# Two transformer layers with feed-forwards and four gated mixing branches

A Trainium2 kernel in raw Bass, and a series of changes to it. Each change is traced through the code, then its result is given.

The kernel loops over two layers, and each layer streams 108 weight units through a ring of three `raw` slots. The sync engine loads a unit, the scalar engine copies it to `whi`, the vector engine subtracts to get `wlo`, and the tensor engine multiplies; `raw0` to `raw2`, `hi_ready`, `lo_ready` and `unit_used` order these steps. Around the units, the scalar engine evaluates activations and moves PSUM results, the vector engine does masking, softmax statistics, convolution taps and gating, and Pool computes reciprocal roots, gains and residual sums. Named events, counted per layer through `ev.wait`, order most other hand-overs between engines, among them uses of the eight PSUM banks.

## The inputs

The reference program's inputs, by name, type and shape:

~~~text
x: float32 [1, 256, 1024]
p: float32 [2, 1, 256, 256]
ffn1_norm_pre: float32 [2, 1024]
ffn1_w_gu: float32 [2, 1024, 5632]
ffn1_w_down: float32 [2, 2816, 1024]
ffn1_norm_post: float32 [2, 1024]
mix_norm_pre: float32 [2, 1024]
w_in: float32 [2, 1024, 6916]
b_forget: float32 [2, 4]
b_gate: float32 [2, 4096]
conv_short: float32 [2, 3, 256]
conv_dw: float32 [2, 31, 256]
conv_dw_bias: float32 [2, 256]
conv_ln_gain: float32 [2, 256]
conv_ln_bias: float32 [2, 256]
attn_sinks: float32 [2, 8]
rel_bias: float32 [32, 8]
w_br_a: float32 [2, 256, 1024]
w_br_b: float32 [2, 256, 1024]
w_br_c: float32 [2, 256, 1024]
w_br_d: float32 [2, 512, 1024]
w_o: float32 [2, 1024, 1024]
mix_norm_post: float32 [2, 1024]
ffn2_norm_pre: float32 [2, 1024]
ffn2_w_gu: float32 [2, 1024, 5632]
ffn2_w_down: float32 [2, 2816, 1024]
ffn2_norm_post: float32 [2, 1024]
ple_norm_gate: float32 [2, 1024]
w_ple_gate: float32 [2, 1024, 1024]
w_ple: float32 [2, 256, 1024]
ple_norm_post: float32 [2, 1024]
~~~

## The kernel

This version passes the check below. Parts that the changes do not touch are left out, as marked.

~~~python
import math
from contextlib import ExitStack
import numpy as np
import concourse.bass as bass
from concourse import mybir
F32 = mybir.dt.float32
F32R = mybir.dt.float32r
ALU = mybir.AluOpType
ACT = mybir.ActivationFunctionType
AX = mybir.AxisListType
D = 1024
SEQ = 256
DEPTH = 2
DFF = 2816
TOK = SEQ // 128
KT = D // 128
HD = 64
AH, DH, DG = 4, 8, 4
CW = 256
KC, KS = 31, 3
EPS = 1e-6
NEG = -1e30
BUCKETS, MAXDIST, WINDOW = 32, 128, 128
QSCALE = HD ** -0.5
C_QA, C_KA, C_VA, C_F = 0, 256, 512, 768
C_BG, C_CG, C_XB = 772, 1028, 1284
C_CA, C_CB = 1540, 1796
C_QD, C_KD, C_VD = 2052, 2564, 2692
HEAD_COLS = 2820
HEAD_CHUNKS = 6
N_IN = HEAD_COLS + 4 * D
UNIT = 2048
NCH = DFF // 256
FFN_UNITS = 3 * NCH
U_FFN1 = 0
U_HEAD = U_FFN1 + FFN_UNITS
U_GATE1 = U_HEAD + 2 * HEAD_CHUNKS
U_BR_B = U_GATE1 + 8
U_BR_A = U_BR_B + 1
U_GATE2 = U_BR_A + 1
U_BR_D = U_GATE2 + 8
U_BR_C = U_BR_D + 2
U_WO = U_BR_C + 1
U_FFN2 = U_WO + 4
U_PLE = U_FFN2 + FFN_UNITS
U_PGATE = U_PLE + 1
UNITS = U_PGATE + 4
RING = 3
assert UNITS % RING == 0
UNIT_INCS = 32
GATE_ORDER = [1, 0, 3, 2]
# ... lines 52 to 56 left out
PIECES = ["A0", "A1", "D0", "D1a", "D1b"]
ROUNDS = {"A0": 1, "A1": 2, "D0": 2, "D1a": 2, "D1b": 2}
NORMS = [3, 0, 4, 8, 1, 5, 2, 6, 7]
def gate_chunk(u):
    for first, g in ((U_GATE1, 0), (U_GATE2, 4)):
        if first <= u < first + 8 and (u - first) % 2:
            return g + (u - first) // 2
    return None
# ... lines 65 to 100 left out
class Events:
    def __init__(self, nc, stack):
        self.nc, self.stack, self.sems, self.places = nc, stack, {}, event_families()
    def sem(self, name):
        name = self.places[name][0] if name in self.places else name
        if name not in self.sems:
            self.sems[name] = self.stack.enter_context(self.nc.semaphore(name))
        return self.sems[name]
    def wait(self, eng, name, L, L1):
        eng.wait_ge(self.sem(name), self.count(eng, name, L, L1))
# ... lines 111 to 115 left out
def build(nc, A, out):
    stack = ExitStack()
    with stack:
        ev = Events(nc, stack)
        sem = ev.sem
        def sb(name, shape, dt=F32):
            return stack.enter_context(nc.sbuf_tensor(name, shape, dt))
# ... lines 123 to 138 left out
        S = sb("S", [128, 2, 1024])
        PT = sb("PT", [128, 8, 128])
# ... lines 141 to 167 left out
        relscr = nc.dram_tensor("rel_scratch", (DH, 128, 512), F32, kind="Internal").ap()
        ps = stack.enter_context(nc.psum_tensor("ps", [128, 8, 512], F32))
        def ms(s, t): return st[:, 2 * s + t:2 * s + t + 1]
        def rs(s, t): return st[:, 32 + 2 * s + t:33 + 2 * s + t]
        def ve(s, t): return st[:, 144 + t:145 + t]
        N_PRE = {0: 3, 1: 4, 3: 5, 4: 6}
        N_PLE = 7
        N_LN = 8
# ... lines 176 to 178 left out
        PIECE = {
# ... lines 180 to 185 left out
        def s_view(p):
            c = PIECE[p]
            n = len(c["heads"])
            return S[:, c["buf"], 0:n * c["nk"] * 128].rearrange("p (h k) -> p h k", h=n)
# ... lines 190 to 196 left out
        PB = [0, 4]
        GB = [6, 2]
        def lnx(t): return proj[:, t, C_CA:C_CA + CW]
        def lnj(t): return proj[:, t, C_CB:C_CB + CW]
# ... lines 201 to 206 left out
        def two(bank, k=2):
            return ps[:, bank, :].rearrange("p (k n) -> p k n", k=k)
        def wide(bank):
            return ps[:, bank:bank + 2, :].rearrange("p a b -> p (a b)")
        Y = {1: 0, 0: 2, 2: 0, 3: 4}
        MERGE_W = {0: "w_br_a", 1: "w_br_b", 2: "w_br_c", 3: "w_br_d"}
        TB = {0: [[2, 3], [2, 3]], 1: [[2, 3], [2, 3]], 2: [[0, 1], [2, 3]], 3: [[4, 5], [4, 5]], 4: [[2, 3], [2, 3]]}
        FB = {0: 4, 1: 4, 2: 4}
        FB[1] = 0
        def gate_bias(eng, L, g):
            c0 = GATE_ORDER[g // 2] * D + (g % 2) * 512
            for c in (256, 0):
                src = A["b_gate"][bass.ds(L, 1), c0 + c:c0 + c + 256]
                eng.dma_start(gbias[:, g % 2, c:c + 256], src.to_broadcast([128, 256]))\
                   .then_inc(sem(f"gbias{g % 2}"), 16)
        block = stack.enter_context(nc.Block())
        @block.sync
        def _(sp):
            def bc(dst, src, name):
                return sp.dma_start(dst, src.to_broadcast([128, dst.shape[-1]])).then_inc(sem(name), 16)
            for t in range(TOK):
                sp.dma_start(h[:, t, :], A["x"][0, t * 128:(t + 1) * 128, :]).then_inc(sem("x_in"), 16)
            with nc.allow_non_contiguous_dma(reason="32 x 8 table, once"):
                sp.dma_start(relT[:, :], A["rel_bias"].rearrange("b h -> h b")).then_inc(sem("rel_in"), 16)
            with sp.Fori(0, DEPTH) as L:
                L1 = sp.snap(L + 1)
                U0 = sp.snap(L * UNITS)
                def free(u, base=None):
                    sp.wait_ge(sem("lo_ready"), (U0 if base is None else base) + (u + 1))
                def load(u, d0, s0, d1, s1, base=None):
                    free(u, base)
                    sp.dma_start(d0, s0).then_inc(sem(f"raw{u % RING}"), 16)
                    sp.dma_start(d1, s1).then_inc(sem(f"raw{u % RING}"), 16)
                def slot(u, k):
                    return raw[:, u % RING, :].rearrange("p (k n) -> p k n", k=k)
                def cols(u, w, r0, c0, n=512):
                    v = slot(u, 4)
                    load(u, v[:, 0:2, 0:n], w[L, r0:r0 + 256, c0:c0 + n].rearrange("(k p) n -> p k n", p=128),
                         v[:, 2:4, 0:n], w[L, r0 + 256:r0 + 512, c0:c0 + n].rearrange("(k p) n -> p k n", p=128))
                def rows(u, w, r0):
                    v = slot(u, 2)
                    load(u, v[:, 0, :], w[L, r0:r0 + 128, :], v[:, 1, :], w[L, r0 + 128:r0 + 256, :])
# ... lines 249 to 255 left out
                def down(u, w, r0, base=None):
                    v = slot(u, 2)
                    load(u, v[:, 0, :], w[L, bass.ds(r0, 128), :], v[:, 1, :], w[L, bass.ds(r0 + 128, 128), :], base)
                def ffn(b, f, extra):
                    wg, wd = A[f"ffn{f}_w_gu"], A[f"ffn{f}_w_down"]
                    gate_up(b, wg, 0, 0)
                    extra(0)
                    gate_up(b + 1, wg, 1, 0)
                    gate_up(b + 2, wg, 0, 256)
                    gate_up(b + 3, wg, 1, 256)
                    extra(1)
                    down(b + 4, wd, 0)
                    with sp.Fori(2, NCH) as j:
                        Uj = sp.snap(U0 + j * 3)
                        c0 = sp.snap(j * 256)
                        r0 = sp.snap(j * 256 - 256)
                        gate_up(b - 1, wg, 0, c0, Uj)
                        gate_up(b, wg, 1, c0, Uj)
                        down(b + 1, wd, r0, Uj)
                    down(b + FFN_UNITS - 1, wd, DFF - 256)
                def small(dst, src):
                    sp.dma_start(dst, src).then_inc(sem("small"), 16)
                def extra1(i):
                    if i == 0:
                        bc(gpre[:, :], A["ffn1_norm_pre"][bass.ds(L, 1), :], "gpre0")
                        return
                    bc(gpost[:, :], A["ffn1_norm_post"][bass.ds(L, 1), :], "gpost0")
                    sp.wait_ge(sem("relscr"), 16)
                    sp.dma_start(bandD[:, :, :], bass.AP(relscr.tensor, 127, [[511, 128], [128 * 512, DH], [1, SEQ]]))\
                      .then_inc(sem("band"), 16)
                    small(cwrow[0:KC, :], A["conv_dw"][L, :, :])
                    small(cwrow[KC:KC + KS, :], A["conv_short"][L, :, :])
# ... lines 288 to 291 left out
                    small(snk[:, :], A["attn_sinks"][bass.ds(L, 1), :].to_broadcast([128, DH]))
                    ev.wait(sp, "hg0_11", L, L1)
                    bc(gpre[:, :], A["mix_norm_pre"][bass.ds(L, 1), :], "gpre1")
                ffn(U_FFN1, 1, extra1)
                for c in range(HEAD_CHUNKS):
                    n = min(512, HEAD_COLS - 512 * c)
                    cols(U_HEAD + 2 * c, A["w_in"], 0, 512 * c, n)
                    cols(U_HEAD + 2 * c + 1, A["w_in"], 512, 512 * c, n)
                    if c == 2:
                        ev.wait(sp, "h0_1", L, L1)
                        bc(gpost[:, :], A["mix_norm_post"][bass.ds(L, 1), :], "gpost1")
                        ev.wait(sp, "hg1_11", L, L1)
                        bc(gpre[:, :], A["ffn2_norm_pre"][bass.ds(L, 1), :], "gpre3")
                        gate_bias(sp, L, 0)
                        gate_bias(sp, L, 1)
                for g in range(8):
                    u = (U_GATE1 if g < 4 else U_GATE2 - 8) + 2 * g
                    c0 = HEAD_COLS + GATE_ORDER[g // 2] * D + (g % 2) * 512
                    cols(u, A["w_in"], 0, c0)
                    cols(u + 1, A["w_in"], 512, c0)
                    if g == 3:
                        rows(U_BR_B, A["w_br_b"], 0)
                        rows(U_BR_A, A["w_br_a"], 0)
                rows(U_BR_D, A["w_br_d"], 0)
                rows(U_BR_D + 1, A["w_br_d"], 256)
                rows(U_BR_C, A["w_br_c"], 0)
                for i in range(4):
                    rows(U_WO + i, A["w_o"], 256 * i)
                def extra2(i):
                    if i == 1:
                        ev.wait(sp, "h1_1", L, L1)
                        bc(gpost[:, :], A["ffn2_norm_post"][bass.ds(L, 1), :], "gpost2")
                        ev.wait(sp, "hg3_11", L, L1)
                        bc(gpre[:, :], A["ple_norm_gate"][bass.ds(L, 1), :], "gpre4")
                        sp.dma_start(pin, A["p"][L, 0, :, :].rearrange("(t p) n -> p t n", p=128))\
                          .then_inc(sem("p_in"), 16)
                ffn(U_FFN2, 2, extra2)
                rows(U_PLE, A["w_ple"], 0)
                for i in range(4):
                    rows(U_PGATE + i, A["w_ple_gate"], 256 * i)
                ev.wait(sp, "h2_1", L, L1)
                bc(gpost[:, :], A["ple_norm_post"][bass.ds(L, 1), :], "gpost3")
            for t in range(TOK):
                sp.wait_ge(sem(f"h3_{t}"), DEPTH + 1)
                sp.dma_start(out[0, t * 128:(t + 1) * 128, :], h[:, t, :]).then_inc(sem("out"), 16)
            sp.wait_ge(sem("out"), 16 * TOK)
        @block.scalar
        def _(act):
            with act.Fori(0, DEPTH) as L:
# ... lines 341 to 344 left out
                def after(name):
                    ev.wait(act, name, L, L1)
                def used(u):
                    act.wait_ge(sem("unit_used"), U0 + (u + 1 + RING))
                def hi(u, n=512):
                    act.wait_ge(sem(f"raw{u % RING}"), R0 + UNIT_INCS * (u // RING + 1))
                    act.wait_ge(sem("unit_used"), U0 + (u + 1))
                    s, d = (v[:, u % RING, :].rearrange("p (k n) -> p k n", k=4)[:, :, 0:n] for v in (raw, whi))
                    act.activation(d, s, ACT.Copy).then_inc(sem("hi_ready"), 1)
                def hi_j(u, Uj, Rj):
                    act.wait_ge(sem(f"raw{u % RING}"), Rj + UNIT_INCS * (u // RING + 1))
                    act.wait_ge(sem("unit_used"), Uj + (u + 1))
                    act.activation(whi[:, u % RING, :], raw[:, u % RING, :], ACT.Copy).then_inc(sem("hi_ready"), 1)
                def mean_square(dst, src, width, junk, name):
                    act.activation(junk, src, ACT.Square, scale=width ** -0.5, accum_out=dst)\
                       .then_inc(sem(name), 1)
                def copy(dst, src, wait, name, scale=1.0):
                    after(wait)
                    act.activation(dst, src, ACT.Copy, scale=scale).then_inc(sem(name), 1)
                def transposed(e, t):
                    for half in range(2):
                        copy(xhi[:, 4 * half:4 * half + 4, t * 128:(t + 1) * 128], two(TB[e][t][half], 4),
                             f"xt{e}_{t}{half}", f"xhi{e}_{t}{half}")
                def pre_stats(e, t, hname):
                    after(f"{hname}_{t}")
                    mean_square(ms(N_PRE[e], t), h[:, t, :], D, gates[:, t, 0:D], f"ms{N_PRE[e]}_{t}")
                def boundary(s, e, nxt):
                    after(f"f{s}_0")
                    mean_square(ms(s, 0), wide(FB[s]), D, hg[:, 0, :], f"ms{s}_0")
                    hi(nxt + 1)
                    transposed(e, 0)
                    used(nxt - 1)
                    mean_square(ms(s, 1), wide(FB[s] + 2), D, hg[:, 1, :], f"ms{s}_1")
                    for t in range(TOK):
                        after(f"n{s}_{t}")
                        act.activation(tmp[:, t, :], wide(FB[s] + 2 * t), ACT.Copy, scale=rs(s, t))\
                           .then_inc(sem(f"tm{s}_{t}"), 1)
                    transposed(e, 1)
                    pre_stats(e, 0, f"h{s}")
                    hi(nxt + 2)
                    pre_stats(e, 1, f"h{s}")
                def ffn(b, f, e):
                    def gate(tok, j, u=None, Uj=None):
                        if tok == 0:
                            act.wait_ge(sem(f"gu{f}"), j)
                        else:
                            act.wait_ge(sem("unit_used"), (U0 if Uj is None else Uj) + (u + 1 + RING))
                        act.activation(silu[:, tok, :], ps[:, tok, 0:256], ACT.Silu,
                                       scale=rs(N_PRE[e], tok)).then_inc(sem(f"silu{f}_{tok}"), 1)
                    def hidden(j, buf):
                        act.wait_ge(sem(f"ht{f}"), j)
                        act.activation(yhi[:, 2 * buf:2 * buf + 2, :], two(2), ACT.Copy).then_inc(sem(f"hthi{f}"), 1)
                    hi(b + 3)
                    for t in range(TOK):
# ... lines 399 to 412 left out
                        hi_j(b + 2, Uj, Rj)
                        for t in range(TOK):
                            gate(t, Hj + 1, b, Uj)
                        hi_j(b + 3, Uj, Rj)
                        hi_j(b + 4, Uj, Rj)
                    hidden(H0 + NCH - 1, 0)
                    hi(b + 32)
                    for t in range(TOK):
                        gate(t, H0 + NCH, b + 30)
                    hi(b + 33)
                    hidden(H0 + NCH, 1)
                def exps(p):
                    c = PIECE[p]
                    v = s_view(p)
                    n = len(c["heads"])
                    after(f"nm_{p}")
                    for i in range(n):
                        ins = act.activation(v[:, i, :], v[:, i, :], ACT.Exp, bias=mx(p)[:, i:i + 1],
                                             accum_out=sums(p)[:, i:i + 1])
                    ins.then_inc(sem(f"ex_{p}"), 1)
                    if p[0] == "D":
                        act.activation(sexp[:, c["buf"], 0:n], sexp[:, c["buf"], 0:n], ACT.Exp)\
                           .then_inc(sem(f"sx_{p}"), 1)
                def probs_t(p, r):
                    n = min(4, len(PIECE[p]["heads"]) * PIECE[p]["nk"] - 4 * r)
                    copy(PT[:, 4 * r:4 * r + n, :], two(PIECE[p]["pt"][r], 4)[:, 0:n, :], f"tp_{p}_{r}", f"te_{p}_{r}")
                def y_hi(p):
                    y0, n, q = yslice(p)
                    copy(yhi[:, y0:y0 + n, q:q + 128],
                         ps[:, PIECE[p]["pv"], 0:n * 128].rearrange("p (k n) -> p k n", k=n), f"pv_{p}", f"yh_{p}")
                def queries(bank, h0, name):
                    v = two(bank)
                    act.activation(qz[0:64, h0:h0 + 4:2, :], v[0:64], ACT.Copy, scale=QSCALE)
                    act.activation(qz[64:128, h0 + 1:h0 + 4:2, :], v[64:128], ACT.Copy, scale=QSCALE)\
                       .then_inc(sem(name), 1)
                def sigmoid_gates(first_chunk, i):
                    act.wait_ge(sem("gate_pre"), act.snap(L * 16) + (2 * first_chunk + 4))
                    act.activation(gates[:, :, (i % 2) * D:(i % 2 + 1) * D], gates[:, :, (i % 2) * D:(i % 2 + 1) * D],
                                   ACT.Sigmoid).then_inc(sem(f"sig{i}"), 1)
                hi(0)
                hi(1)
                for t in range(TOK):
                    transposed(0, t)
                for t in range(TOK):
                    pre_stats(0, t, "h3")
                hi(2)
                ffn(U_FFN1, 1, 0)
                boundary(0, 1, U_HEAD)
                for u in range(U_HEAD, U_WO + 4):
                    if U_HEAD < u < U_WO + 3:
                        hi(u + 2, HEAD_COLS - 5 * 512 if u + 2 in (U_GATE1 - 2, U_GATE1 - 1) else 512)
                    if U_HEAD <= u < U_GATE1 and (u - U_HEAD) % 2:
                        c = (u - U_HEAD) // 2
                        n = min(512, HEAD_COLS - 512 * c)
                        for t in range(TOK):
                            after(f"rs{N_PRE[1]}_{t}")
                            after(f"head{c}") if t == 0 else used(u)
                            act.activation(proj[:, t, 512 * c:512 * c + n], ps[:, 2 * (c % 2) + t, 0:n],
                                           ACT.Copy, scale=rs(N_PRE[1], t)).then_inc(sem(f"proj{c}_{t}"), 1)
                    g = gate_chunk(u - 2)
                    if g is not None and g < 6:
# ... lines 474 to 477 left out
                        act.activation(zt[:, 1], zt[:, 0], ACT.Abs).then_inc(sem("zabs"), 1)
                        after("zabs")
                        act.activation(zt[:, 1], zt[:, 1], ACT.Exp, scale=-1.0).then_inc(sem("zexp"), 1)
                        after("zexp")
                        act.activation(zt[:, 1], zt[:, 1], ACT.Ln, bias=1.0).then_inc(sem("zln"), 1)
                    if u == 39:
                        after("tA")
                        queries(4, 0, "qA")
                        copy(kz[:, :, :], two(5), "tA", "kA")
                    if u == 42:
                        exps("A0")
                    if u == 43:
                        exps("A1")
                    if u == 44:
                        probs_t("A0", 0)
                    if u == 45:
                        y_hi("A0")
                        probs_t("A1", 0)
                        probs_t("A1", 1)
                    if u == 46:
                        y_hi("A1")
                        for t in range(TOK):
# ... lines 500 to 511 left out
                    if u == 48:
                        after("tD")
                        queries(6, 0, "qD0")
                        queries(7, 4, "qD1")
                    if u == 49:
                        copy(kz[:, :, :], two(4), "tDk", "kD")
                        copy(gpad[:, :, KC - 1:], two(5), "tC", "gT")
                    if u == 50:
                        copy(yhi[:, Y[1]:Y[1] + 2, :], acc[:, :, :], "yb", "ybh")
                    if u == 51:
                        exps("D0")
                    if u == 52:
                        probs_t("D0", 0)
                        probs_t("D0", 1)
                        for i in range(2):
                            sigmoid_gates(2 * i, i)
                    if u == 53:
                        y_hi("D0")
                    if u == 57:
                        exps("D1a")
                    if u == 58:
                        exps("D1b")
                    if u == 59:
                        probs_t("D1a", 0)
                        probs_t("D1a", 1)
                    if u == 60:
                        y_hi("D1a")
                    if u == 61:
                        probs_t("D1b", 0)
                        probs_t("D1b", 1)
                    if u == 62:
                        y_hi("D1b")
                        for t in range(TOK):
                            after(f"xc{t}")
                            mean_square(ms(N_LN, t), lnx(t), CW, lnj(t), f"ms{N_LN}_{t}")
                        for i in range(2):
                            sigmoid_gates(4 + 2 * i, 2 + i)
                    if u == 63:
                        after("lny")
                        act.activation(lnj2, lnx2, ACT.Sigmoid).then_inc(sem("lnsig"), 1)
                    if u == 64:
                        copy(yhi[:, Y[2]:Y[2] + 2, :], two(7), "t6", "ych")
                    if u == 65:
                        for t in range(TOK):
                            transposed(2, t)
                boundary(1, 3, U_FFN2)
# ... lines 558 to 566 left out
                for t in range(TOK):
                    after(f"rs{N_PRE[4]}_{t}")
                    after("gd") if t == 0 else used(UNITS - 1)
                    act.activation(gates[:, t, D:2 * D], wide(GB[t]), ACT.Sigmoid,
                                   scale=rs(N_PRE[4], t)).then_inc(sem(f"pg_{t}"), 1)
        @block.vector
        def _(dve):
            dve.memset(st[:, 0:40], 0.0).then_inc(sem("lo_ready"), RING)
            dve.memset(st[:, 40:80], 0.0).then_inc(sem("unit_used"), RING)
            dve.memset(st[:, 80:160], 0.0)
            dve.memset(lf[:, :, :, :], 0.0).then_inc(sem("lf0"), 1)
# ... lines 578 to 581 left out
            with dve.Fori(0, DEPTH) as L:
# ... lines 583 to 586 left out
                def after(name):
                    ev.wait(dve, name, L, L1)
                def used(u):
                    dve.wait_ge(sem("unit_used"), U0 + (u + 1 + RING))
                def lo(u, n=512, Uj=None):
                    dve.wait_ge(sem("hi_ready"), (U0 if Uj is None else Uj) + (u + 1))
                    d, a, b = (v[:, u % RING, :].rearrange("p (k n) -> p k n", k=4)[:, :, 0:n]
                               for v in (wlo, raw, whi))
                    dve.tensor_tensor(d, a, b, ALU.subtract).then_inc(sem("lo_ready"), 1)
                def minus(dst, a, b, wait, name):
                    after(wait)
                    dve.tensor_tensor(dst, a, b, ALU.subtract).then_inc(sem(name), 1)
                def transposed(e, t):
                    for half in range(2):
                        k, q = slice(4 * half, 4 * half + 4), slice(t * 128, (t + 1) * 128)
                        minus(xlo[:, k, q], two(TB[e][t][half], 4), xhi[:, k, q],
                              f"xhi{e}_{t}{half}", f"xlo{e}_{t}{half}")
                def premult(e, t, hname):
                    dve.wait_ge(sem(f"gpre{e}"), L16)
                    after(f"{hname}_{t}")
                    for half in range(2):
                        c = slice(512 * half, 512 * half + 512)
                        dve.tensor_tensor(hg[:, t, c], h[:, t, c], gpre[:, c], ALU.mult)\
                           .then_inc(sem(f"hg{e}_{t}{half}"), 1)
                def boundary(s, e, nxt):
                    for t in range(TOK):
                        after(f"gg{s}")
                        after(f"rs{s}_{t}")
                        dve.scalar_tensor_tensor(out=hg[:, t, :], in0=wide(FB[s] + 2 * t), scalar=rs(s, t),
                                                 in1=gpre[:, :], op0=ALU.mult, op1=ALU.mult)\
                           .then_inc(sem(f"n{s}_{t}"), 1)
                        after(f"n{s}_{t}")
                        for half in range(2):
                            c = slice(512 * half, 512 * half + 512)
                            dve.tensor_tensor(hg[:, t, c], hg[:, t, c], hpre[:, t, c], ALU.add)\
                               .then_inc(sem(f"hg{e}_{t}{half}"), 1)
                        transposed(e, t)
                        lo(nxt + 1 + t)
                def ffn(b, f, e):
                    def act_up(tok, j):
                        dve.wait_ge(sem(f"silu{f}_{tok}"), j)
                        dve.scalar_tensor_tensor(out=hact[:, tok, :], in0=ps[:, tok, 256:512],
                                                 scalar=rs(N_PRE[e], tok), in1=silu[:, tok, :],
                                                 op0=ALU.mult, op1=ALU.mult).then_inc(sem(f"hact{f}_{tok}"), 1)
                    def hidden(j, buf):
                        dve.wait_ge(sem(f"hthi{f}"), j)
                        dve.tensor_tensor(ylo[:, 2 * buf:2 * buf + 2, :], two(2), yhi[:, 2 * buf:2 * buf + 2, :],
                                          ALU.subtract).then_inc(sem(f"htlo{f}"), 1)
                    lo(b + 3)
                    for t in range(TOK):
                        act_up(t, H0 + 1)
                    lo(b + 4)
                    hidden(H0 + 1, 0)
                    lo(b + 5)
                    for t in range(TOK):
                        act_up(t, H0 + 2)
                    lo(b + 6)
                    lo(b + 7)
                    with dve.Fori(2, NCH - 1) as j:
                        Hj = dve.snap(H0 + j)
                        Uj = dve.snap(U0 + j * 3)
                        hidden(Hj, 0)
                        lo(b + 2, Uj=Uj)
                        for t in range(TOK):
                            act_up(t, Hj + 1)
                        lo(b + 3, Uj=Uj)
                        lo(b + 4, Uj=Uj)
                    hidden(H0 + NCH - 1, 0)
                    lo(b + 32)
                    for t in range(TOK):
                        act_up(t, H0 + NCH)
                    lo(b + 33)
                    hidden(H0 + NCH, 1)
                def softmax_in(p):
                    c = PIECE[p]
                    n, nk, v = len(c["heads"]), c["nk"], s_view(p)
                    after(f"sc_{p}")
                    if p[0] == "A":
                        m = maskA[:, SEQ - 128 * nk:].unsqueeze(1).to_broadcast([128, n, 128 * nk])
                    else:
                        m = bandD[:, c["heads"][0]:c["heads"][0] + n, SEQ - 128 * nk:]
                    dve.tensor_tensor(v, ps_view(p), m, ALU.add).then_inc(sem(f"sm_{p}"), 1)
                    after(f"sm_{p}")
                    dve.tensor_reduce(sums(p)[:, 0:n], v, AX.X, ALU.max).then_inc(sem(f"ma_{p}"), 1)
                    after(f"ma_{p}")
                    if p[0] == "A":
                        dve.tensor_scalar(mx(p)[:, 0:n], sums(p)[:, 0:n], -1.0, None, ALU.mult)\
                           .then_inc(sem(f"nm_{p}"), 1)
                        return
                    sk = snk[:, c["heads"][0]:c["heads"][0] + n]
                    dve.tensor_tensor(sums(p)[:, 0:n], sums(p)[:, 0:n], sk, ALU.max).then_inc(sem(f"mb_{p}"), 1)
                    after(f"mb_{p}")
                    dve.tensor_tensor(sexp[:, c["buf"], 0:n], sk, sums(p)[:, 0:n], ALU.subtract)
                    dve.tensor_scalar(mx(p)[:, 0:n], sums(p)[:, 0:n], -1.0, None, ALU.mult)\
                       .then_inc(sem(f"nm_{p}"), 1)
                def softmax_out(p):
                    c = PIECE[p]
                    n = len(c["heads"])
                    if p[0] == "D":
                        after(f"sx_{p}")
                        dve.tensor_tensor(sums(p)[:, 0:n], sums(p)[:, 0:n], sexp[:, c["buf"], 0:n], ALU.add)\
                           .then_inc(sem(f"sa_{p}"), 1)
                        after(f"sa_{p}")
                    else:
                        after(f"ex_{p}")
                    dve.reciprocal(sums(p)[:, 0:n], sums(p)[:, 0:n]).then_inc(sem(f"rc_{p}"), 1)
                def y_lo(p):
                    y0, n, q = yslice(p)
                    minus(ylo[:, y0:y0 + n, q:q + 128],
                          ps[:, PIECE[p]["pv"], 0:n * 128].rearrange("p (k n) -> p k n", k=n),
                          yhi[:, y0:y0 + n, q:q + 128], f"yh_{p}", f"yl_{p}")
# ... lines 698 to 704 left out
                                ins = dve.tensor_scalar(acc[:, c, :], x, w, None, ALU.mult)
                        else:
                            dve.wait_ge(sem(f"{name}{c}"), base + k)
                            ins = dve.scalar_tensor_tensor(out=acc[:, c, :], in0=x, scalar=w, in1=acc[:, c, :],
                                                           op0=ALU.mult, op1=ALU.add)
                        ins.then_inc(sem(f"{name}{c}"), 1)
                def branch(i, u, gate_slot, bank):
                    after(f"sig{i}")
                    for q in range(4):
                        after(f"br{i}_{q}") if q < 3 else used(u)
                        t, n = q // 2, q % 2
                        g = gates[:, t, gate_slot * D + n * 512:gate_slot * D + n * 512 + 512]
                        m = hg[:, t, n * 512:n * 512 + 512]
                        dve.tensor_tensor(m if i == 0 else g, ps[:, bank + q, :], g, ALU.mult)\
                           .then_inc(sem(f"gb{i}_{q}"), 1)
                        if i == 3:
                            after(f"add2_{q}")
                            after(f"gb{i}_{q}")
                            dve.tensor_tensor(m, m, g, ALU.add).then_inc(sem(f"merged_{q}"), 1)
                premult(0, 0, "h3")
                premult(0, 1, "h3")
                lo(0)
                transposed(0, 0)
                lo(1)
                transposed(0, 1)
                lo(2)
                ffn(U_FFN1, 1, 0)
                boundary(0, 1, U_HEAD)
                C0 = dve.snap(L * KC)
                B0 = dve.snap(L * KS)
                dve.wait_ge(sem("small"), dve.snap(L * (16 * 7)) + 16 * 7)
                for u in range(U_HEAD, U_WO + 4):
                    if U_HEAD < u < U_WO + 3:
                        lo(u + 2, HEAD_COLS - 5 * 512 if u + 2 in (U_GATE1 - 2, U_GATE1 - 1) else 512)
                    g = gate_chunk(u)
                    if g is not None:
                        dve.wait_ge(sem(f"gbias{g % 2}"), dve.snap(L * 128) + 32 * (g // 2 + 1))
                        if g == 6:
                            after("add1_3")
                        for t in range(TOK):
                            after(f"gate{g}") if t == 0 else used(u)
                            dve.scalar_tensor_tensor(
                                out=gates[:, t, (g % 4) * 512:(g % 4) * 512 + 512], in0=ps[:, 2 * (g % 2) + t, :],
                                scalar=rs(N_PRE[1], t), in1=gbias[:, g % 2, :],
                                op0=ALU.mult, op1=ALU.add).then_inc(sem("gate_pre"), 1)
                    if u == 37:
                        for t in range(TOK):
# ... lines 752 to 767 left out
                            ins = dve.tensor_scalar(decL[:, hh, :], ps[:, 6, SEQ:], cstc[:, 1:2],
                                                    cstc[:, 2 + hh:3 + hh], ALU.add, ALU.mult)
                        ins.then_inc(sem("dec"), 1)
                        after("tcw")
                        dve.tensor_copy(cwT[:, :, :], ps[:, 7, 0:70].rearrange("p (k n) -> p k n", k=2))\
                           .then_inc(sem("cw"), 1)
                    if u == 42:
                        softmax_in("A0")
                        softmax_in("A1")
                    if u == 43:
                        softmax_out("A0")
                        softmax_out("A1")
                    if u == 45:
                        y_lo("A0")
                    if u == 46:
                        y_lo("A1")
                    if u == 48:
                        after("uT")
                        after("cw")
                        dve.memset(upad[:, :, 0:KS - 1], 0.0).then_inc(sem("pad0"), 1)
                        after("pad0")
                        for k in range(KS):
                            tap(k, upad, KC, B0, "cb", False)
                        after("bgT")
                        for c in range(2):
                            dve.wait_ge(sem(f"cb{c}"), B0 + KS)
                        dve.tensor_tensor(acc[:, :, :], acc[:, :, :], bgT[:, :, :], ALU.mult).then_inc(sem("yb"), 1)
                    if u == 50:
                        minus(ylo[:, Y[1]:Y[1] + 2, :], acc[:, :, :], yhi[:, Y[1]:Y[1] + 2, :], "ybh", "ybl")
                        dve.wait_ge(sem("band"), L16)
                        softmax_in("D0")
                    if u == 51:
                        softmax_out("D0")
                        after("gT")
                        dve.memset(gpad[:, :, 0:KC - 1], 0.0).then_inc(sem("pad1"), 1)
                        after("ybl")
                        after("pad1")
                    if 51 <= u < 61:
                        k0 = 3 * (u - 51)
                        for k in range(k0, KC if u == 60 else k0 + 3):
                            tap(k, gpad, 0, C0, "cc", True)
                    if u == 53:
# ... lines 810 to 822 left out
                    if u == 62:
                        y_lo("D1b")
                        after("t5")
                        dve.tensor_reduce(st[:, 146:148], two(6), AX.X, ALU.add).then_inc(sem("lnsum"), 1)
                        after("lnsum")
                        dve.tensor_scalar(st[:, 148:150], st[:, 146:148], -1.0 / CW, None, ALU.mult)\
                           .then_inc(sem("lnmean"), 1)
                        after("lnmean")
                        for t in range(TOK):
                            dve.tensor_scalar(lnx(t), two(6)[:, t, :], st[:, 148 + t:149 + t], None, ALU.add)\
                               .then_inc(sem(f"xc{t}"), 1)
                        for t in range(TOK):
                            after(f"rs{N_LN}_{t}")
                            dve.scalar_tensor_tensor(out=lnx(t), in0=lnx(t), scalar=rs(N_LN, t), in1=lnp[:, 0, :],
                                                     op0=ALU.mult, op1=ALU.mult).then_inc(sem(f"lng{t}"), 1)
                    if u == 64:
                        minus(ylo[:, Y[2]:Y[2] + 2, :], two(7), yhi[:, Y[2]:Y[2] + 2, :], "ych", "ycl")
# ... lines 840 to 848 left out
                for u in range(U_PGATE + 2, UNITS):
                    lo(u)
                dve.wait_ge(sem("gpost3"), L16)
                for t in range(TOK):
                    after(f"rs{N_PLE}_{t}")
# ... lines 854 to 863 left out
        def _(pool):
# ... lines 865 to 902 left out
            with pool.Fori(0, DEPTH) as L:
                L1 = pool.snap(L + 1)
                L16 = pool.snap(L * 16 + 16)
                def after(name):
                    ev.wait(pool, name, L, L1)
                def root(s, ts=range(TOK)):
                    for t in ts:
                        after(f"ms{s}_{t}")
                        pool.tensor_tensor(ve(s, t), ms(s, t), epsc[:, 0:1], ALU.add).then_inc(sem(f"ve{s}_{t}"), 1)
                        after(f"ve{s}_{t}")
                        pool.tensor_tensor(rs(s, t), ve(s, t), epsc[:, 4:5], ALU.pow).then_inc(sem(f"rs{s}_{t}"), 1)
                def tt(dst, a, b, op, name):
                    pool.tensor_tensor(dst, a, b, op).then_inc(sem(name), 1)
                def gains(s, e):
                    if s == 1:
                        after("merged_3")
                    pool.wait_ge(sem(f"gpre{e}"), L16)
                    for t in range(TOK):
                        tt(hpre[:, t, :], h[:, t, :], gpre[:, :], ALU.mult, f"hp{s}_{t}")
                    pool.wait_ge(sem(f"gpost{s}"), L16)
                    if s != 1:
                        tt(gpost[:, :], gpost[:, :], epsc[:, 8:9].to_broadcast([128, D]), ALU.mult, f"gh{s}")
                        after(f"gh{s}")
                    after(f"hp{s}_1")
                    tt(gpre[:, :], gpre[:, :], gpost[:, :], ALU.mult, f"gg{s}")
                def residual(s, e):
                    def scale(t):
                        after(f"tm{s}_{t}")
                        tt(tmp[:, t, :], tmp[:, t, :], gpost[:, :], ALU.mult, f"tg{s}_{t}")
                    def add(t):
                        after(f"tg{s}_{t}")
                        tt(h[:, t, :], h[:, t, :], tmp[:, t, :], ALU.add, f"h{s}_{t}")
                    root(s)
                    scale(0)
                    add(0)
                    scale(1)
                    root(N_PRE[e], [0])
                    add(1)
                    root(N_PRE[e], [1])
                def normalise(p):
                    after(f"rc_{p}")
                    v = s_view(p)
                    n, w = len(PIECE[p]["heads"]), 128 * PIECE[p]["nk"]
                    tt(v, v, sums(p)[:, 0:n].unsqueeze(2).to_broadcast([128, n, w]), ALU.mult, f"pn_{p}")
                def add_branch(i, gate_slot):
                    for q in range(4):
                        after(f"gb{i}_{q}")
# ... lines 950 to 981 left out
        def _(pe):
            with pe.Fori(0, DEPTH) as L:
# ... lines 984 to 987 left out
                def after(name):
                    ev.wait(pe, name, L, L1)
                def split(u, Uj=None):
                    pe.wait_ge(sem("lo_ready"), (U0 if Uj is None else Uj) + (u + 1 + RING))
# ... lines 992 to 1055 left out
                    def hidden(j):
                        for t in range(TOK):
                            pe.wait_ge(sem(f"hact{f}_{t}"), j)
                        for k in range(2):
                            for t in range(TOK):
                                ins = transpose(two(2)[:, k, t * 128:(t + 1) * 128], hact[:, t, 128 * k:128 * k + 128])
                        ins.then_inc(sem(f"ht{f}"), 1)
                    def down(u, t, buf, first, last, ks=range(2)):
                        return unit_rows(u, yhi, ylo, 2 * buf, t, 4 + 2 * t, first, last, ks=ks)
# ... lines 1065 to 1123 left out
                def probs_t(p, r, wait):
                    c = PIECE[p]
                    after(f"pn_{p}")
                    if wait:
                        after(wait)
                    blocks = [(i, k) for i in range(len(c["heads"])) for k in range(c["nk"])][4 * r:4 * r + 4]
                    for n, (i, k) in enumerate(blocks):
                        ins = transpose(two(c["pt"][r], 4)[:, n, :], s_view(p)[:, i, 128 * k:128 * k + 128])
                    ins.then_inc(sem(f"tp_{p}_{r}"), 1)
# ... lines 1133 to 1346 left out
INPUTS = ["x", "p", "ffn1_norm_pre", "ffn1_w_gu", "ffn1_w_down", "ffn1_norm_post", "mix_norm_pre", "w_in",
# ... lines 1348 to 1351 left out
def kernel(**inputs):
# ... lines 1353 to 1356 left out
    for name in INPUTS:
        a = np.ascontiguousarray(inputs[name])
        arrays[f"in_{name}"] = a
        aps[name] = nc.dram_tensor(f"in_{name}", a.shape, mybir.dt.from_np(a.dtype), kind="ExternalInput").ap()
    out = nc.dram_tensor("out_0", (1, SEQ, D), F32, kind="ExternalOutput").ap()
# ... lines 1362 to 1365 left out
~~~

## The check

Each version is built for the chip and then run in the instruction-level simulator with its race detector on. The run must end, and the outputs must be finite and agree with the reference within bounds. A version can fail by a data race (a PSUM bank conflict among them), a semaphore race, a deadlock, NaN or inf, wrong values, a read of memory that it has not written, or a refusal by the build. The simulator fills memory that was never written with NaN and refuses most reads of bytes that still belong to an earlier tile.

## Change 1, to the kernel above

~~~diff
--- before.py
+++ after.py
@@ -419,8 +419,8 @@
                     hi(b + 32)
                     for t in range(TOK):
                         gate(t, H0 + NCH, b + 30)
+                    hidden(H0 + NCH, 1)
                     hi(b + 33)
-                    hidden(H0 + NCH, 1)
                 def exps(p):
                     c = PIECE[p]
                     v = s_view(p)
@@ -459,8 +459,13 @@
                 ffn(U_FFN1, 1, 0)
                 boundary(0, 1, U_HEAD)
                 for u in range(U_HEAD, U_WO + 4):
+                    if u == 53:
+                        y_hi("D0")
                     if U_HEAD < u < U_WO + 3:
                         hi(u + 2, HEAD_COLS - 5 * 512 if u + 2 in (U_GATE1 - 2, U_GATE1 - 1) else 512)
+                    if u == 42:
+                        exps("A0")
+                        exps("A1")
                     if U_HEAD <= u < U_GATE1 and (u - U_HEAD) % 2:
                         c = (u - U_HEAD) // 2
                         n = min(512, HEAD_COLS - 512 * c)
@@ -484,10 +489,6 @@
                         after("tA")
                         queries(4, 0, "qA")
                         copy(kz[:, :, :], two(5), "tA", "kA")
-                    if u == 42:
-                        exps("A0")
-                    if u == 43:
-                        exps("A1")
                     if u == 44:
                         probs_t("A0", 0)
                     if u == 45:
~~~

On the scalar engine the change issues the last `hidden` before `hi(b + 33)`, moves `exps("A1")` from `u == 43` to `u == 42`, and puts a call of `y_hi("D0")` ahead of `hi` at `u == 53`. Two things are to be checked: whether `yh_D0` rises per layer by exactly what its waiters count, and whether `nm_A1` can arrive without the scalar engine passing `u == 42`.

`y_hi(p)` is one `copy`: it waits on `pv_{p}`, reads PSUM bank `PIECE[p]["pv"]`, writes `yhi[:, y0:y0 + n, q:q + 128]` and adds 1 to `yh_{p}`. The diff adds a call for D0 at the top of `u == 53`, and the older `y_hi("D0")` under the later `if u == 53:` stays. Each layer now adds 2 to `yh_D0`.

At `u == 42` the vector engine issues `lo(44)`, `softmax_in("A0")` and `softmax_in("A1")` in turn. `hi(44)` precedes both moved `exps` calls, and the printed waits of `softmax_in` are on `sc_`, `sm_` and `ma_`, none of which the printed scalar code signals, so no printed line breaks the second place.

Between the two D0 copies stands only `hi(55)`, which waits on `raw1` and `unit_used`. The second copy waits on `pv_D0`, already met. Nothing between the two copies waits on `yh_D0`, so two writes of the same `yhi` columns are unordered, which is a data race. A chip is exposed too: the first increment releases `y_lo`, which reads the same bank as the second copy.

Verdict: it fails with a data race.

Result: the version failed with a data race.

~~~text
RaceCondition: Single-core race (core 0)
WRITE(yhi) without proper synchronization with prior op WRITE(yhi) which is Activation instruction #167, but this WRITE is only synchronized with Activation instructions through #164.
Prior Instruction I-1406 : ACT Activation wait:S[pv_]>=R[Activation_tmp_1359] out=[dt.float32r@yhi_set+1024:[[2048, 128], [256, 4], [1, 128]]] in=[dt.float32@ps_set+3072:[[4096, 128], [1, 512]], 0, 1, 0] func=ActivationFunctionType.Copy  update:S[yh_]++1
Current Instruction I-1413 : ACT Activation wait:S[pv_]>=R[Activation_tmp_1359] out=[dt.float32r@yhi_set+1024:[[2048, 128], [256, 4], [1, 128]]] in=[dt.float32@ps_set+3072:[[4096, 128], [1, 512]], 0, 1, 0] func=ActivationFunctionType.Copy  update:S[yh_]++1
~~~

## Change 2, to the kernel above

~~~diff
--- before.py
+++ after.py
@@ -369,17 +369,15 @@
                     after(f"{hname}_{t}")
                     mean_square(ms(N_PRE[e], t), h[:, t, :], D, gates[:, t, 0:D], f"ms{N_PRE[e]}_{t}")
                 def boundary(s, e, nxt):
-                    after(f"f{s}_0")
-                    mean_square(ms(s, 0), wide(FB[s]), D, hg[:, 0, :], f"ms{s}_0")
-                    hi(nxt + 1)
-                    transposed(e, 0)
-                    used(nxt - 1)
-                    mean_square(ms(s, 1), wide(FB[s] + 2), D, hg[:, 1, :], f"ms{s}_1")
                     for t in range(TOK):
-                        after(f"n{s}_{t}")
+                        after(f"f{s}_0") if t == 0 else used(nxt - 1)
+                        mean_square(ms(s, t), wide(FB[s] + 2 * t), D, hg[:, t, :], f"ms{s}_{t}")
+                        after(f"rs{s}_{t}")
                         act.activation(tmp[:, t, :], wide(FB[s] + 2 * t), ACT.Copy, scale=rs(s, t))\
                            .then_inc(sem(f"tm{s}_{t}"), 1)
-                    transposed(e, 1)
+                        if t == 0:
+                            hi(nxt + 1)
+                        transposed(e, t)
                     pre_stats(e, 0, f"h{s}")
                     hi(nxt + 2)
                     pre_stats(e, 1, f"h{s}")
@@ -932,8 +930,9 @@
                     def add(t):
                         after(f"tg{s}_{t}")
                         tt(h[:, t, :], h[:, t, :], tmp[:, t, :], ALU.add, f"h{s}_{t}")
-                    root(s)
+                    root(s, [0])
                     scale(0)
+                    root(s, [1])
                     add(0)
                     scale(1)
                     root(N_PRE[e], [0])
~~~

The change makes the scalar engine's `boundary` run token by token, starts the `tmp` copy on `rs{s}_{t}` instead of `n{s}_{t}`, and splits Pool's `root(s)` around `scale(0)`. Two things are to be checked: whether the scalar and vector reads of `wide(FB[s] + 2 * t)` are kept apart as PSUM requires, and whether `ms{s}_1` after `transposed(e, 0)` closes no wait cycle.

`FB[0]` is 4, so at the first boundary `wide(FB[s] + 2 * t)` for token 0 is PSUM banks 4 and 5 on all 128 partitions. The vector engine waits on `gg0` and `rs0_0`, reads them in its `scalar_tensor_tensor` and signals `n0_0`. The scalar copy into `tmp` reads the same banks, and its wait is now `after(f"rs{s}_{t}")`. Pool's `rs0_0` precedes both reads but puts neither before the other. The removed wait on `n{s}_{t}` was what did so.

`ms{s}_1` now follows `tm{s}_0`, `hi(nxt + 1)` and `transposed(e, 0)`. The vector engine's token 0 work waits on `gg{s}` and `rs{s}_0`, not on `rs{s}_1`. Pool needs `ms{s}_0`, then `tm{s}_0`, both issued earlier, before it waits on `ms{s}_1`. These waits close no cycle.

The first place decides. The Trainium skill's page "PSUM — Partial Sum Buffer" states that two engines on one bank and quadrant collide, reads against reads included. The scalar and vector reads of bank 4 can overlap, so this is a data race.

Verdict: it fails with a data race.

Result: the version failed with a data race.

~~~text
PsumBankConflict: PSUM bank conflict (core 0): Activation READ(ps) and the earlier DVE READ(ps) both use PSUM bank 4, partitions 0-31, and nothing orders them: the earlier instruction is DVE instruction #83 and engine Activation is only synchronized with DVE instructions through #82. Two engines may not access one 2048-byte PSUM bank within the same 32-partition quadrant at the same time, reads included and whether or not their bytes overlap (here partitions 0-127 on DVE and 0-127 on Activation): the bank is one single-ported RAM per partition and the hardware does not arbitrate. On trn2 the NEFF runs to completion and NRT reports TRAINIUM_NC_ERROR_TYPE_PSUM_COLLISION (NRT_EXEC_COMPLETED_WITH_ERR, code 1004), a colliding read can return corrupted data and a colliding Activation or DVE write is mostly dropped; measured for every pairing of a PE write, an Activation read or write and a DVE read or write in one block, clean across quadrants and across banks. Order the two with a semaphore wait, or put them on different banks. (neuron-cc's scheduler fences such pairs, in a pass concourse does not run; Tile serializes the accesses to each PSUM bank.)
[cut]
~~~

## Change 3, to the kernel above

~~~diff
--- before.py
+++ after.py
@@ -273,6 +273,10 @@
                         gate_up(b, wg, 1, c0, Uj)
                         down(b + 1, wd, r0, Uj)
                     down(b + FFN_UNITS - 1, wd, DFF - 256)
+                def used_gains(residual, product):
+                    counts = [sp.snap(ev.count(sp, name, L, L1)) for name in (residual, product)]
+                    sp.wait_ge(sem(residual), counts[0])
+                    sp.wait_ge(sem(product), counts[1])
                 def small(dst, src):
                     sp.dma_start(dst, src).then_inc(sem("small"), 16)
                 def extra1(i):
@@ -298,9 +302,8 @@
                     cols(U_HEAD + 2 * c, A["w_in"], 0, 512 * c, n)
                     cols(U_HEAD + 2 * c + 1, A["w_in"], 512, 512 * c, n)
                     if c == 2:
-                        ev.wait(sp, "h0_1", L, L1)
+                        used_gains("h0_1", "hg1_11")
                         bc(gpost[:, :], A["mix_norm_post"][bass.ds(L, 1), :], "gpost1")
-                        ev.wait(sp, "hg1_11", L, L1)
                         bc(gpre[:, :], A["ffn2_norm_pre"][bass.ds(L, 1), :], "gpre3")
                         gate_bias(sp, L, 0)
                         gate_bias(sp, L, 1)
@@ -319,12 +322,11 @@
                     rows(U_WO + i, A["w_o"], 256 * i)
                 def extra2(i):
                     if i == 1:
-                        ev.wait(sp, "h1_1", L, L1)
-                        bc(gpost[:, :], A["ffn2_norm_post"][bass.ds(L, 1), :], "gpost2")
-                        ev.wait(sp, "hg3_11", L, L1)
-                        bc(gpre[:, :], A["ple_norm_gate"][bass.ds(L, 1), :], "gpre4")
+                        used_gains("h1_1", "hg3_11")
                         sp.dma_start(pin, A["p"][L, 0, :, :].rearrange("(t p) n -> p t n", p=128))\
                           .then_inc(sem("p_in"), 16)
+                        bc(gpost[:, :], A["ffn2_norm_post"][bass.ds(L, 1), :], "gpost2")
+                        bc(gpre[:, :], A["ple_norm_gate"][bass.ds(L, 1), :], "gpre4")
                 ffn(U_FFN2, 2, extra2)
                 rows(U_PLE, A["w_ple"], 0)
                 for i in range(4):
@@ -932,8 +934,9 @@
                     def add(t):
                         after(f"tg{s}_{t}")
                         tt(h[:, t, :], h[:, t, :], tmp[:, t, :], ALU.add, f"h{s}_{t}")
-                    root(s)
+                    root(s, [0])
                     scale(0)
+                    root(s, [1])
                     add(0)
                     scale(1)
                     root(N_PRE[e], [0])
~~~

The change gathers four of the sync engine's waits into `used_gains`, placed before the `gpost`, `gpre` and `pin` loads, issues `pin` first, and splits Pool's `root(s)` around `scale(0)`. Two things are to be checked: whether both waits in `used_gains` can be met before the loads now queued behind them, and whether `tm{s}_0` can arrive before Pool has produced `rs{s}_1`.

At `c == 2` units 37 and 38 are already issued. The load of unit 38 passed `free` only after `lo(35)`, and the vector engine issues `lo(35)` at the end of `boundary(0, 1, U_HEAD)`, behind the add that signals `hg1_11`. `h0_1` needs `tm0_1`, the old `gpost` and `ms4_0`; none needs unit 39 or `gpost1`. In the second feed-forward, units 70 to 73 precede `extra2(1)`, and `boundary(1, 3, U_FFN2)` uses `hi` and `lo` no further than unit 72; its gains wait on `gpre3` and `gpost1`, whose loads are issued at `c == 2`. Both waits can be met. Pool's `scale` has read `gpost` before `h{s}_1`, the vector engine has read `gpre` before `hg{e}_11`, and `pin` stays behind both waits.

In `boundary` the scalar engine issues `ms{s}_0`, `transposed(e, 0)` and `ms{s}_1`, then waits on `n{s}_0` for `tm{s}_0`. `n{s}_0` needs `gg{s}` and `rs{s}_0`; `rs{s}_1` is needed first by `n{s}_1`, for token 1. So `scale(0)` does not depend on `rs{s}_1`. `root(s, [1])` then finds `ms{s}_1` issued ahead of `tm{s}_0`, and `rs{s}_1` comes before `scale(1)` waits on `tm{s}_1`.

Verdict: it passes the check.

Result: the version passed the check.
